# A change to a kernel

A Trainium2 kernel in raw Bass. Each change is traced through the code before it is run; then its result is given, and at the end why.

## The inputs

From the reference program:

~~~python
D_MODEL = 1024
BATCH = 1
SEQ = 512
DEPTH = 1
GRID_W = 64
CTX_LEN = 256
RET_HEADS = 4
RET_DK = D_MODEL // RET_HEADS
RET_DV = 2 * D_MODEL // RET_HEADS
RET_CHUNK = 128
DIFF_DH = 64
DIFF_HEADS = D_MODEL // (2 * DIFF_DH)
DIFF_DV = 2 * DIFF_DH
Q_BLOCK = 128
N_EXPERTS = 32
TOP_K = 4
D_FF = D_MODEL
SWIGLU_LIMIT = 7.0
SWIGLU_ALPHA = 1.702
MOE_BLOCK = 128
ROPE_BASE = 10000.0
EPS = 1e-6
RET_QK_W = RET_HEADS * RET_DK
RET_V_W = RET_HEADS * RET_DV
DIFF_QK_W = DIFF_HEADS * 2 * DIFF_DH
DIFF_V_W = DIFF_HEADS * DIFF_DV
IN_SPLITS = (RET_QK_W, RET_QK_W, RET_V_W, RET_V_W, DIFF_QK_W, DIFF_QK_W, DIFF_V_W, D_MODEL, D_MODEL)
IN_COLS = sum(IN_SPLITS)
kernel_name = "hybrid_retention_diffattn_moe_dit_block"
_drawn_inputs = setup_inputs
def setup_inputs(seed: int = 0) -> dict:
    key = jax.random.key(seed)
    ks = jax.random.split(key, 32)
    f32 = jnp.float32
    nrm = lambda k, shape, s: jax.random.normal(k, shape, f32) * s
    decay_base = jnp.asarray(np.log(2.0 ** (5 + np.arange(RET_HEADS)) - 1.0), f32)
    return {
        "x": nrm(ks[0], (BATCH, SEQ, D_MODEL), 1.0),
        "c": nrm(ks[1], (BATCH, D_MODEL), 1.0),
        "ctx": nrm(ks[2], (BATCH, CTX_LEN, D_MODEL), 1.0),
        "c_ctx": nrm(ks[3], (D_MODEL,), 1.0),
        "norm1_g": 1.0 + nrm(ks[4], (DEPTH, D_MODEL), 0.1),
        "norm2_g": 1.0 + nrm(ks[5], (DEPTH, D_MODEL), 0.1),
        "w_mod": nrm(ks[6], (DEPTH, D_MODEL, 6 * D_MODEL), 0.5 * D_MODEL ** -0.5),
        "b_mod": nrm(ks[7], (DEPTH, 6 * D_MODEL), 0.02),
        "w_in": nrm(ks[8], (DEPTH, D_MODEL, IN_COLS), D_MODEL ** -0.5),
        "ret_decay_logit": decay_base[None, None, :] + nrm(ks[9], (DEPTH, 2, RET_HEADS), 0.1),
        "ret_norm_g": 1.0 + nrm(ks[10], (DEPTH, RET_HEADS, RET_DV), 0.1),
        "diff_q_norm_g": 1.0 + nrm(ks[11], (DEPTH, DIFF_DH), 0.1),
        "diff_k_norm_g": 1.0 + nrm(ks[12], (DEPTH, DIFF_DH), 0.1),
        "diff_lambda": nrm(ks[13], (DEPTH, 4, DIFF_DH), 0.1),
        "diff_norm_g": 1.0 + nrm(ks[14], (DEPTH, DIFF_DV), 0.1),
        "w_br_ret": nrm(ks[15], (DEPTH, RET_V_W, D_MODEL), RET_V_W ** -0.5),
        "w_br_diff": nrm(ks[16], (DEPTH, DIFF_V_W, D_MODEL), DIFF_V_W ** -0.5),
        "w_out": nrm(ks[17], (DEPTH, D_MODEL, D_MODEL), D_MODEL ** -0.5),
        "router_w": nrm(ks[18], (DEPTH, D_MODEL, N_EXPERTS), D_MODEL ** -0.5),
        "router_b": nrm(ks[19], (DEPTH, N_EXPERTS), 0.01),
        "exp_w1": nrm(ks[20], (DEPTH, N_EXPERTS, D_MODEL, 2 * D_FF), D_MODEL ** -0.5),
        "exp_b1": nrm(ks[21], (DEPTH, N_EXPERTS, 2 * D_FF), 0.02),
        "exp_w2": nrm(ks[22], (DEPTH, N_EXPERTS, D_FF, D_MODEL), D_FF ** -0.5),
        "exp_b2": nrm(ks[23], (DEPTH, N_EXPERTS, D_MODEL), 0.02),
    }
def setup_inputs(seed=0):
    import zlib
    import numpy as np
    out = dict(_drawn_inputs(seed))
    spreads = {}
    factors = {'ret_norm_g': 3.147,
     'diff_q_norm_g': 5.822,
     'diff_k_norm_g': 6.012,
     'diff_lambda': 8.0,
     'diff_norm_g': 2.776,
     'router_b': 4.099,
     'exp_b1': 8.0,
     'exp_b2': 8.0}
    for name, (base, spread) in spreads.items():
        noise = np.random.default_rng([zlib.crc32(name.encode()), seed]).standard_normal(out[name].shape)
        drawn = base * np.exp(spread * noise) if base else spread * noise
        out[name] = __import__('jax').numpy.asarray(drawn.astype(out[name].dtype))
    for name, factor in factors.items():
        out[name] = (out[name] * factor).astype(out[name].dtype)
    return out
~~~

## The kernel

This version passes the check below. Parts that the changes do not touch are left out, as marked.

~~~python
from contextlib import ExitStack
import concourse.bass as bass
from concourse import mybir
F32 = mybir.dt.float32
F32R = mybir.dt.float32r
BF16 = mybir.dt.bfloat16
I32 = mybir.dt.int32
U32 = mybir.dt.uint32
ALU = mybir.AluOpType
ACT = mybir.ActivationFunctionType
AX = mybir.AxisListType
P = 128
D = 1024
KC = D // P
L = 512
LT = L // P
C = 256
CT = C // P
T = L + C
TT = T // P
COL = 512
KH = 4
# ... lines 23 to 27 left out
DK = D // RET_HEADS
# ... lines 29 to 31 left out
DH = 64
HG = 4
# ... lines 34 to 37 left out
ALPHA = 1.702
# ... lines 39 to 52 left out
C_ID = 0
# ... lines 54 to 58 left out
C_IOTA = C_ROPE_D + LT * 2 * DH
# ... lines 60 to 70 left out
A_PROB = 0
A_AT = 3072
A_OY, A_DV, A_DQT, A_DKT = 4608, 5632, 8704, 10752
# ... lines 74 to 79 left out
A_BSRC, A_BR = 1024, 0
A_GAP = 13312
A_RT = 15872
A_EW = 10240
A_XG, A_Y, A_GS, A_TH, A_AC = 0, 1024, 2048, 3072, 9216
MOD_A = 2 * D // COL
MOD_BEFORE = {3: (4, 5, 6), 4: (7,), 5: (8,), 6: (9,), 7: (10,)}
def mod_bank(c):
    return c if c < MOD_A else 6 + c % 2
# ... lines 89 to 94 stand in the diff
    return j if isinstance(i, int) and i == 0 else i * MOE_N - (MOE_N - FIRST) + j
def rounds(i, j):
    return j // ERAW if isinstance(i, int) and i == 0 else i * (MOE_N // ERAW) + (j - (MOE_N - FIRST)) // ERAW
def gb_bank(n):
    return (6, 7, 2, 3, 4, 5)[n % 6]
def raw_slot(i, j):
    return j % ERAW if isinstance(i, int) and i == 0 else (j - (MOE_N - FIRST)) % ERAW
class Steps:
    def __init__(self, eng, sem, base=0):
        self.eng, self.sem, self.base, self.k = eng, sem, base, 0
    def did(self, ins):
        ins.then_inc(self.sem, 1)
        self.k += 1
    def wait(self):
        self.eng.wait_ge(self.sem, self.base + self.k)
def build(nc, a, scratch):
    mod_d, h2_d, list_d, acc_d, accr_d = scratch
    ctx = ExitStack()
    with ctx:
        def sb(name, shape, dt=F32):
            return ctx.enter_context(nc.sbuf_tensor(name, shape, dt))
        def sem(name):
            return ctx.enter_context(nc.semaphore(name))
        cst = sb("cst", [P, N_CONST])
        raw = sb("raw", [P, NRAW, KH, COL])
        whi = sb("whi", [P, NSPL, KH, COL], F32R)
        wlo = sb("wlo", [P, NSPL, KH, COL], F32R)
        hhi = sb("hhi", [P, KC, T], F32R)
        hlo = sb("hlo", [P, KC, T], F32R)
        yhi = sb("yhi", [P, KH, L], F32R)
        ylo = sb("ylo", [P, KH, L], F32R)
        ar = sb("ar", [P, A_WORDS])
        cc = sb("cc", [P, KC, 2])
        ct = sb("ct", [P, KC, 2])
        mcols = sb("mcols", [P, 5, KC])
        ones = sb("ones", [P, 16])
        ss = sb("ss", [P, 16])
        sm = sb("sm", [P, 16])
        rs = sb("rs", [P, 16])
        rs2 = sb("rs2", [P, 8])
        half = sb("half", [P, 16])
        hsc = sb("hsc", [P, RET_HEADS, 8])
        hs = sb("hs", [P, 8])
        gqk = sb("gqk", [P, 2, DH])
        dng = sb("dng", [P, 1])
        lam = sb("lam", [P, 8])
        nmx = sb("nmx", [P, 2, 2])
# ... lines 142 to 148 stand in the diff
            n = 1
            for s in shape:
                n *= s
            v = ar[:, off:off + n]
            if len(shape) == 1:
                return v
            names = "abc"[:len(shape)]
            return v.rearrange("p (%s) -> p %s" % (" ".join(names), " ".join(names)),
                               **{names[k]: shape[k] for k in range(len(shape) - 1)})
        ps = ctx.enter_context(nc.psum_tensor("ps", [P, 8, 512], F32))
        psf = ps[:, :, :].rearrange("p b n -> p (b n)")
        ident = cst[:, C_ID:C_ID + P]
# ... lines 161 to 229 left out
        p_done = sem("p_done")
        a_done = sem("a_done")
        at_turned = sem("at_turned")
        at_out = sem("at_out")
        ov_done = sem("ov_done")
        ob_out = sem("ob_out")
        ob_sum = sem("ob_sum")
        ob_rstd = sem("ob_rstd")
        yd_done = sem("yd_done")
        yd_turned = sem("yd_turned")
        yd_hi = sem("yd_hi")
        yd_lo = sem("yd_lo")
        bd_done = sem("bd_done")
# ... lines 243 to 348 left out
        def act_gate(act, hi, used, base, done, after=None):
            per = 0
            for cg in range(2):
# ... lines 352 to 354 left out
                for f in range(4):
# ... lines 356 to 358 left out
                    act.activation(F(A_TMP if base == GA0 else A_OY, 2, 512)[:, c % 2, :], ps[:, c, :],
                                   ACT.Tanh, scale=0.5).then_inc(gg_tanh, 1)
# ... lines 361 to 364 left out
        def bias_thirds(dve, tl, bias, c):
# ... lines 366 to 369 left out
            cols = slice(c * 1024, (c + 1) * 1024)
# ... lines 371 to 381 left out
        def dve_gate(dve, lo, base, done, summed=None, low=None):
# ... lines 383 to 385 left out
            for cg in range(2):
                lo(base, per, 0, 2 * cg + 1)
                lo(base, per, 0, 2 * cg + 2)
                for f in range(4):
# ... lines 390 to 396 left out
                    V.scalar_tensor_tensor(out=acc[:, c, :],
                                           in0=F(A_TMP if base == GA0 else A_OY, 2, 512)[:, c % 2, :], scalar=1.0,
                                           in1=acc[:, c, :], op0=ALU.add, op1=ALU.mult).then_inc(gg_out, 1)
# ... lines 400 to 406 left out
        def _(sp):
# ... lines 408 to 431 left out
            def ret_head(h, js):
                for j in js:
                    if j < 2:
                        load(w_in[:, bass.ds(h * DK + (RQ, RK)[j], DK)].rearrange("(k p) n -> p k n", p=P),
                             RET0, RET_N, h, j, cols=DK)
# ... lines 437 to 463 left out
            for off, src in ((A_GFB, mod_d[0:1, 5 * D:6 * D]), (A_GAB, mod_d[0:1, 2 * D:3 * D]),
                             (A_A2B, mod_d[0:1, 4 * D:5 * D]), (A_SH2B, mod_d[0:1, 3 * D:4 * D]),
                             (A_HT, a["norm2_g"])):
                sp.dma_start(F(off, D), src.broadcast_to((P, D))).then_inc(vec2, 16)
# ... lines 468 to 476 left out
            sp.dma_start(rb[:, :], a["router_b"].broadcast_to((P, N_EXPERTS))).then_inc(rw_loaded, 16)
# ... lines 478 to 533 left out
        def _(pool):
            st = Steps(pool, pool_pre)
            pool.dma_start(cst[:, :], a["consts"]).then_inc(s_const, 16)
            pool.dma_start(F(A_BMOD, 6 * D)[0:2, :], a["b_mod"].broadcast_to((2, 6 * D))).then_inc(s_bmod, 16)
            pool.dma_start(mcols[:, 4, :], a["norm1_g"].rearrange("o (k p) -> p (o k)", p=P),
                           allow_slow_non_contiguous=True).then_inc(s_small, 16)
            pool.dma_start(lgx[:, :], a["ret_decay_logit"].rearrange("o n -> o n").broadcast_to((P, 8))).then_inc(s_small, 16)
# ... lines 541 to 543 left out
            pool.dma_start(gqk[:, 0, :], a["diff_q_norm_g"].broadcast_to((P, DH))).then_inc(s_small, 16)
            pool.dma_start(gqk[:, 1, :], a["diff_k_norm_g"].broadcast_to((P, DH))).then_inc(s_small, 16)
            pool.dma_start(dng[:, :], a["diff_norm_g"].rearrange("o p -> p o"),
                           allow_slow_non_contiguous=True).then_inc(s_small, 16)
            pool.dma_start(lamt[:, :, :].rearrange("p a b -> p (a b)"),
                           a["diff_lambda"].broadcast_to((P, 4 * DH))).then_inc(s_small, 16)
# ... lines 550 to 571 left out
            rstd(ss[:, 0:TT], TT, D, st).then_inc(x_rstd, 1)
# ... lines 573 to 576 left out
            with pool.Fori(0, RET_HEADS) as h:
                pool.wait_ge(o_sq, at(h, LT, LT))
                rstd(ss[:, 0:LT], LT, DV, Steps(pool, pool_r, h)).then_inc(o_rstd, 1)
# ... lines 580 to 582 left out
            with pool.Fori(0, GROUPS) as g:
                for t in range(LT + TT):
# ... lines 585 to 590 left out
                    rstd(ss[:, 0:8], 8, DH, Steps(pool, pool_d, at(g, PD, t)), out=rs[:, 0:8] if t % 2 else rs2[:, 0:8]).then_inc(q_rstd, 1)
                for t in range(LT):
                    pool.wait_ge(ob_sum, at(g, LT, t + 1))
                    rstd(ss[:, 8:12], HG, 2 * DH, Steps(pool, pool_d, at(g, PD, LT + TT + t)),
                         out=rs[:, 8:12]).then_inc(ob_rstd, 1)
            pool.wait_ge(m_lo, KC)
            pool.memset(allone, 1.0).then_inc(ones_made, 1)
            for t in range(LT):
                pool.wait_ge(n2_sq, t + 1)
                rstd(ss[:, t:t + 1], 1, D, Steps(pool, pool_t, t), out=rs[:, t:t + 1], m0=t).then_inc(n2_rstd, 1)
# ... lines 601 to 616 left out
            pool.tensor_copy(sel[0:96, :], eye3[:, 0:1].broadcast_to((96, P))).then_inc(sel_ready, 1)
# ... lines 618 to 641 left out
            def scatter(i):
                pool.wait_ge(y_out, i * 2 + 2)
                hold()
                pool.indirect_dma_start(acc_d, bass.IndirectOffsetOnAxis(ap=cur[:, 0:1], axis=0),
                                        F(A_Y, D), None, compute_op=ALU.add).then_inc(y_added, 16)
# ... lines 647 to 669 left out
        def _(act):
            def hi(base, per, i, j):
# ... lines 672 to 675 left out
                act.activation(whi[:, j % NSPL, :, :], raw[:, s, :, :], ACT.Copy).then_inc(hi_made, 1)
# ... lines 677 to 681 left out
            act.activation(ct[:, :, :], cc[:, :, :], ACT.Tanh, scale=0.5).then_inc(c_tanh, 1)
# ... lines 683 to 685 left out
            for t in range(TT):
# ... lines 687 to 689 left out
                act.activation(F(A_SQ, D), F(A_X, TT, D)[:, t, :], ACT.Square,
                               accum_out=ss[:, t:t + 1]).then_inc(x_sq, 1)
# ... lines 692 to 698 left out
            for k in range(KC):
                act.wait_ge(h_turned, k + 1)
                act.activation(hhi[:, k, 0:L], ps[:, 2 * (k % 3), :], ACT.Identity,
                               bias=mcols[:, 0, k:k + 1], scale=mcols[:, 1, k:k + 1]).then_inc(h_hi, 1)
                act.activation(hhi[:, k, L:T], ps[:, 2 * (k % 3) + 1, 0:C], ACT.Identity,
                               bias=mcols[:, 2, k:k + 1], scale=mcols[:, 3, k:k + 1]).then_inc(h_hi, 1)
# ... lines 705 to 711 left out
            with act.Fori(0, RET_HEADS) as h:
# ... lines 713 to 715 left out
                act.activation(F(A_DEC, 1536)[:, WIN:WIN + 640], cst[:, C_WIN + 256:C_WIN + WIN], ACT.Exp,
                               scale=hs[:, 0:1], bias=hs[:, 2:3]).then_inc(r_exp, 1)
                act.activation(F(A_TMP, 1024)[:, 0:640], cst[:, C_WIN + 256:C_WIN + WIN], ACT.Exp,
                               scale=hs[:, 1:2], bias=hs[:, 3:4]).then_inc(r_exp, 1)
# ... lines 720 to 723 left out
                for f in range(4):
                    act.activation(rawqk[:, f, :], ps[:, f, :], ACT.Copy,
                                   scale=DK ** -0.5 if f < 2 else 1.0).then_inc(qk_out, 1)
                act.activation(F(A_KT, 2, T)[:, :, L:T], ps[:, 4, :].rearrange("p (c n) -> p c n", c=2),
                               ACT.Copy).then_inc(qk_out, 1)
# ... lines 729 to 731 left out
                for t in range(TT):
                    act.activation(F(A_V, TT, DV)[:, t, :], ps[:, (5 + t) % 8, :], ACT.Copy).then_inc(v_out, 1)
# ... lines 734 to 736 left out
                for t in range(LT):
                    act.activation(F(A_GATE, LT, DV)[:, t, :], ps[:, 3 + t, :], ACT.Tanh,
                                   scale=0.5).then_inc(g_tanh, 1)
                for t in range(LT):
# ... lines 741 to 743 left out
                    act.activation(F(A_TMP, L), ps[:, (5 + t) % 8, :], ACT.Square,
                                   accum_out=ss[:, t:t + 1]).then_inc(o_sq, 1)
                for c in range(4):
                    act.wait_ge(yt_done, at(h, LT, LT))
                    act.activation(yhi[:, c, :], ps[:, 1 + c, :], ACT.Identity,
                                   scale=hs[:, 4 + c:5 + c]).then_inc(yt_hi, 1)
# ... lines 750 to 754 left out
            with act.Fori(0, GROUPS) as g:
# ... lines 756 to 758 left out
                rawt = F(A_PROB, TT, 512)
                def tile_out(n, bank):
                    act.activation(rawt[:, n % TT, :], ps[:, bank, :], ACT.Copy).then_inc(q_raw, 1)
# ... lines 762 to 767 left out
                for t in range(TT):
                    n = LT + t
                    if n >= TT:
                        q = n - TT
                        act.wait_ge(q_turned, at(g, LT + TT, q + 1))
                        act.activation(F(A_DQT, HG, L)[:, :, q * P:(q + 1) * P],
                                       ps[:, 2 + q % 2, :].rearrange("p (c n) -> p c n", c=HG),
                                       ACT.Copy).then_inc(q_out, 1)
                    tile_out(n, (4 + t) % 8)
                def k_turned(t):
                    act.wait_ge(q_turned, at(g, LT + TT, LT + t + 1))
                    act.activation(F(A_DKT, HG, T)[:, :, t * P:(t + 1) * P],
                                   ps[:, 2 + t % 2, :].rearrange("p (c n) -> p c n", c=HG),
                                   ACT.Copy).then_inc(q_out, 1)
# ... lines 782 to 787 left out
                for t in range(TT):
                    act.activation(F(A_DV, TT, 512)[:, t, :], ps[:, (4 + t) % 8, :],
                                   ACT.Copy).then_inc(dv_out, 1)
                k_turned(TT - 1)
                hi(*B, 7)
                NU = LT * HG
                def softmax(u, s):
                    act.wait_ge(mx_done, at(g, NU, u + 1))
                    act.activation(F(A_PROB, 2, 2, T)[:, u % 2, s, :],
                                   psf[:, (u % 2) * 1536 + s * T:(u % 2) * 1536 + (s + 1) * T],
                                   ACT.Exp, bias=nmx[:, u % 2, s:s + 1],
# ... lines 799 to 830 stand in the diff
            act.wait_ge(accr_stored, 16)
            act.dma_start(F(A_ACC2, 4096), accr_d).then_inc(accr_back, 16)
            def merged_high(c):
                act.wait_ge(m_sum, c + 1)
                if c == KH:
                    act.wait_ge(w_used, OUT0 - RET0)
                act.activation(mhi[c], F(A_ACC, KC, L)[:, c, :], ACT.Copy, scale=0.5).then_inc(m_hi, 1)
            act_gate(act, hi, used, GB0, 8, merged_high)
            for j in range(2, 4):
                hi(OUT0, 0, 0, j)
            for t in range(LT):
# ... lines 842 to 844 left out
                act.activation(F(A_ACC2, D), F(A_XN, LT, D)[:, t, :], ACT.Square,
                               accum_out=ss[:, t:t + 1]).then_inc(n2_sq, 1)
            act.wait_ge(n2_sq, LT)
            def gate_exp(t):
                act.wait_ge(g_arg, t + 1)
                act.activation(gate[:, t, :], topv[:, t, 4:8], ACT.Exp,
                               accum_out=gsum[:, t, 0:1]).then_inc(g_exp, 1)
            for t in range(LT):
                for q in range(2):
                    act.wait_ge(h2_turned, 2 * t + q + 1)
                    act.activation(F(A_H2T, KC, L)[:, 4 * q:4 * q + 4, t * P:(t + 1) * P],
                                   ps[:, q, :].rearrange("p (c n) -> p c n", c=4), ACT.Copy).then_inc(h2_out, 1)
# ... lines 857 to 859 left out
            def hi_e(i, j):
# ... lines 861 to 866 left out
                act.activation(e_whi[j % ESPL], e_raw[s], ACT.Copy).then_inc(e_hi, 1)
            xthi = yhi[:, 0:2, :].rearrange("p a (k n) -> p (a k) n", n=P)
            acthi = ylo[:, 0:2, :].rearrange("p a (k n) -> p (a k) n", n=P)
            def x_high(n):
                for q in range(2):
                    act.wait_ge(xt_turned, n * 2 + q + 1)
                    act.activation(xthi[:, 4 * q:4 * q + 4, :], ps[:, q, :].rearrange("p (c n) -> p c n", c=4),
                                   ACT.Copy).then_inc(xt_hi, 1)
            def tanh(i, hf):
                act.wait_ge(glu_min, i * 2 + hf + 1)
                act.activation(F(A_TH, 2, COL)[:, hf, :], F(A_GS, 2, COL)[:, hf, :], ACT.Tanh,
                               scale=0.5 * ALPHA).then_inc(glu_tanh, 1)
            def act_high(i):
                for hf in range(2):
                    act.wait_ge(act_turned, i * 2 + hf + 1)
                    act.activation(acthi[:, 4 * hf:4 * hf + 4, :], ps[:, hf, :].rearrange("p (c n) -> p c n", c=4),
                                   ACT.Copy, scale=0.5).then_inc(act_hi, 1)
            def give_y(i, last):
                act.wait_ge(cur_ready, i + 1)
                act.wait_ge(e_used, last + 1)
                for c in range(2):
                    act.activation(F(A_Y, D)[:, c * COL:(c + 1) * COL], ps[:, 6 + c, :], ACT.Copy,
                                   scale=cur[:, 1:2].bitcast(F32)).then_inc(y_out, 1)
# ... lines 890 to 903 left out
            act.activation(denseT, ps[0:N_EXPERTS, 1, :], ACT.Copy).then_inc(dense_out, 1)
            for t in range(LT):
                rows_out = F((A_Y, A_GS, A_TH, A_AC)[t], D)
                for c in range(2):
                    act.wait_ge(gb_done, 2 * LT if t == LT - 1 else 2 * t + c + 1)
                    act.activation(rows_out[:, c * COL:(c + 1) * COL], ps[:, gb_bank(2 * t + c), :],
                                   ACT.Copy).then_inc(gb_out, 1)
# ... lines 911 to 933 left out
        def _(dve):
# ... lines 935 to 958 left out
            V.tensor_reduce(lam[:, 0:2], lamt[:, 0:4:2, :], AX.X, ALU.add).then_inc(r_arg, 1)
# ... lines 960 to 995 left out
            def mod_row(c):
                dve.wait_ge(mod_used, 2 * c + 2)
                V.tensor_tensor(bm[0:2, c, :], ps[0:2, mod_bank(c), :], bm[0:2, c, :], ALU.add).then_inc(mod_rows, 1)
# ... lines 999 to 1007 left out
            V.scalar_tensor_tensor(out=mcols[:, 3, :], in0=mcols[:, 3, :], scalar=1.0, in1=mcols[:, 4, :],
                                   op0=ALU.add, op1=ALU.mult).then_inc(mod_vec, 1)
# ... lines 1010 to 1030 left out
            with dve.Fori(0, RET_HEADS) as h:
# ... lines 1032 to 1042 left out
                V.tensor_tensor(dec[:, 0:WIN], dec[:, 0:WIN], F(A_TMP, 1024)[:, 0:WIN], ALU.add).then_inc(r_head, 1)
# ... lines 1044 to 1053 left out
                for f in range(4):
# ... lines 1055 to 1057 left out
                    if f % 2 == 0:
                        cos = cst[:, c0:c0 + GRID_H].unsqueeze(2).broadcast_to((P, GRID_H, GRID_W))
                        sin = cst[:, c0 + GRID_H:c0 + 2 * GRID_H].unsqueeze(2).broadcast_to((P, GRID_H, GRID_W))
                    else:
                        b0 = c0 + 2 * GRID_H
                        cos = cst[:, b0:b0 + GRID_W].unsqueeze(1).broadcast_to((P, GRID_H, GRID_W))
                        sin = cst[:, b0 + GRID_W:b0 + 2 * GRID_W].unsqueeze(1).broadcast_to((P, GRID_H, GRID_W))
# ... lines 1065 to 1069 left out
                    dst = F(A_QT, 2, L)[:, f, :] if f < 2 else F(A_KT, 2, T)[:, f - 2, 0:L]
                    V.tensor_tensor(dst, tmp[:, 0, :], tmp[:, 1, :], ALU.add).then_inc(rope_done, 1)
# ... lines 1072 to 1075 left out
                for t in range(LT):
                    dve.wait_ge(g_tanh, at(h, LT, t + 1))
                    V.scalar_tensor_tensor(out=gt[:, t, :], in0=gt[:, t, :], scalar=1.0, in1=ps[:, 3 + t, :],
                                           op0=ALU.add, op1=ALU.mult).then_inc(g_out, 1)
# ... lines 1080 to 1088 left out
                for t in range(LT):
                    V.scalar_tensor_tensor(out=gt[:, t, :], in0=ps[:, (5 + t) % 8, :], scalar=rs[:, t:t + 1],
                                           in1=gt[:, t, :], op0=ALU.mult, op1=ALU.mult).then_inc(y_done, 1)
                for c in range(4):
                    dve.wait_ge(yt_hi, at(h, 4, c + 1))
                    V.scalar_tensor_tensor(out=ylo[:, c, :], in0=ps[:, 1 + c, :], scalar=hs[:, 4 + c:5 + c],
                                           in1=yhi[:, c, :].bitcast(F32), op0=ALU.mult,
                                           op1=ALU.subtract).then_inc(yt_lo, 1)
                for f in range(KC):
                    if f == 4:
                        lo(*B, 8)
                    branch_ready(*B, br_done, f)
                    V.tensor_tensor(acc[:, f, :], acc[:, f, :], ps[:, branch_bank(f), :], ALU.add).then_inc(br_out, 1)
                assert sr.k == RS, sr.k
            dve_gate(dve, lo, GA0, 0)
            sq = F(A_AT, 3, 512)
            with dve.Fori(0, GROUPS) as g:
# ... lines 1106 to 1112 stand in the diff
                lo(*B, 3)
                rawt = F(A_PROB, TT, 512)
                def norm_rope(n):
                    r = rawt[:, n % TT, :]
                    heads = lambda v: v.rearrange("p (g d) -> p g d", d=DH)
                    is_k, t = (0, n) if n < LT else (1, n - LT)
                    dve.wait_ge(q_raw, at(g, NQ, n + 1))
                    if n:
                        dve.wait_ge(q_ready, at(g, NQ, n))
                    dve.wait_ge(q_sq, at(g, NQ, n + 1))
                    V.tensor_reduce(ss[:, 0:8], heads(sq[:, 2, :]), AX.X, ALU.add).then_inc(q_sum, 1)
                    sd.did(V.tensor_tensor(heads(r), heads(r), gqk[:, is_k, :].unsqueeze(1).broadcast_to((P, 8, DH)),
                                           ALU.mult))
                    sd.wait()
                    if t < LT:
                        tab = cst[:, C_ROPE_D + t * 2 * DH:C_ROPE_D + (t + 1) * 2 * DH]
                        cos = tab[:, 0:DH].unsqueeze(1).broadcast_to((P, 8, DH))
                        V.tensor_tensor(heads(sq[:, 0, :]), heads(r), cos, ALU.mult)
                        halves = lambda v: v.rearrange("p (g s d) -> p g s d", s=2, d=16)
                        sin = tab[:, DH:2 * DH].rearrange("p (a s d) -> p a s d", s=2, d=16)
                        for hf in range(2):
                            for ax in range(2):
                                pick = lambda v, s: v.rearrange("p (g x s d) -> p g x s d", x=2, s=2, d=16)[:, :, ax, s, :]
                                sd.did(V.tensor_tensor(pick(sq[:, 1, :], hf), pick(r, 1 - hf),
                                                       sin[:, ax, hf, :].unsqueeze(1).broadcast_to((P, 8, 16)),
                                                       ALU.mult))
                        sd.wait()
                        sd.did(V.tensor_tensor(r, sq[:, 0, :], sq[:, 1, :], ALU.add))
                        sd.wait()
                    dve.wait_ge(q_rstd, at(g, NQ, n + 1))
                    V.tensor_tensor(heads(r), heads(r), (rs if n % 2 else rs2)[:, 0:8].unsqueeze(2).broadcast_to((P, 8, DH)),
# ... lines 1144 to 1154 left out
                def biggest(u):
                    dve.wait_ge(s_done, at(g, NU, u + 1))
                    s0 = (u % 2) * 1536
                    V.tensor_reduce(nmx[:, u % 2, :], psf[:, s0:s0 + 2 * T].rearrange("p (s n) -> p s n", s=2),
                                    AX.X, ALU.max, negate=True).then_inc(mx_done, 1)
                def combine(u):
                    pr = F(A_PROB, 2, 2, T)[:, u % 2]
                    r = rd[:, u // HG % 2, u % HG, :]
                    dve.wait_ge(p_done, at(g, 2 * NU, 2 * u + 2))
                    sd.did(V.reciprocal(r, den[:, u % 2, :]))
                    sd.wait()
                    sd.did(V.scalar_tensor_tensor(out=ratio[:, u % 2, :], in0=r[:, 1:2], scalar=den[:, u % 2, 0:1],
                                                  in1=lam[:, 5:6], op0=ALU.mult, op1=ALU.mult))
# ... lines 1168 to 1199 stand in the diff
                        lo(*B, 8)
                    branch_ready(*B, bd_done, f)
                    V.tensor_tensor(acc[:, f, :], acc[:, f, :], ps[:, branch_bank(f), :], ALU.add).then_inc(bd_out, 1)
                assert sd.k == DS, sd.k
            tl = Steps(dve, tail)
            acc2 = F(A_ACC2, KC, L)
            def merged(c):
                if c == 0:
                    dve.wait_ge(accr_back, 16)
                dve.wait_ge(gg_out, KC + c + 1)
                V.tensor_tensor(acc[:, c, :], acc[:, c, :], acc2[:, c, :], ALU.add).then_inc(m_sum, 1)
# ... lines 1211 to 1223 left out
            tl.did(V.scalar_tensor_tensor(out=F(A_A2B, D), in0=F(A_A2B, D), scalar=1.0, in1=F(A_HT, D),
                                          op0=ALU.add, op1=ALU.mult))
            def new_x(c, t):
# ... lines 1227 to 1232 left out
                tmpx = cst[:, (C_WIN, C_ROPE_D)[t % 2]:(C_WIN, C_ROPE_D)[t % 2] + COL]
                if 4 * c + t >= 2:
                    dve.wait_ge(xn_done, 4 * c + t - 1)
                tl.did(V.tensor_tensor(tmpx, ps[:, 4 * c + t, :], F(A_GAB, D)[:, c * COL:(c + 1) * COL], ALU.mult))
                tl.wait()
                V.tensor_tensor(xn[:, t, c * COL:(c + 1) * COL], xn[:, t, c * COL:(c + 1) * COL], tmpx,
                                ALU.add).then_inc(xn_done, 1)
            def norm2(t):
# ... lines 1241 to 1245 left out
                tl.did(V.scalar_tensor_tensor(out=ht, in0=xn[:, t, :], scalar=rs[:, t:t + 1], in1=F(A_A2B, D),
                                              op0=ALU.mult, op1=ALU.mult))
                tl.wait()
                V.tensor_tensor(ht, ht, F(A_SH2B, D), ALU.add).then_inc(n2_done, 1)
# ... lines 1250 to 1283 left out
            def place(t):
# ... lines 1285 to 1292 left out
                for n in range(n0, n1):
                    tl.wait()
                    tl.did(V.tensor_tensor_reduce(out=junk32[:, :], in0=onehot[:, n, :], in1=ps[:, 4 + t, 0:N_EXPERTS],
                                                  scale=1.0, scalar=0.0, op0=ALU.mult, op1=ALU.add,
                                                  accum_out=slot[:, n:n + 1]))
                tl.wait()
                V.scalar_tensor_tensor(out=lrow[:, n0:n1], in0=slot[:, n0:n1], scalar=float(N_EXPERTS),
                                       in1=topf[:, t, 0:TOP_K], op0=ALU.mult, op1=ALU.add).then_inc(route_ready, 1)
# ... lines 1301 to 1322 left out
            V.tensor_scalar(count_i[0:1, 0:1], ps[0:1, 0, 2 * (OVER + 2):2 * (OVER + 2) + 1], float(N_EXPERTS), None,
                            ALU.add).then_inc(items_ready, 1)
# ... lines 1325 to 1353 left out
            def activate(i, between):
                ms = lambda k: i * MS + k
                dve.wait_ge(e_used, chunk(i, FIRST - 1) + 1)
                for hf in range(2):
                    V.tensor_scalar(gs[:, hf, :], ps[:, 2 + hf, :], LIMIT, None, ALU.min).then_inc(glu_min, 1)
                between()
                for hf in range(2):
                    V.tensor_scalar(ac[:, hf, :], ps[:, 4 + hf, :], -LIMIT, LIMIT, ALU.max, ALU.min).then_inc(moe_step, 1)
                for hf in range(2):
                    dve.wait_ge(glu_tanh, i * 2 + hf + 1)
                    V.scalar_tensor_tensor(out=gs[:, hf, :], in0=th[:, hf, :], scalar=1.0, in1=gs[:, hf, :],
                                           op0=ALU.add, op1=ALU.mult).then_inc(moe_step, 1)
                for hf in range(2):
                    dve.wait_ge(moe_step, ms(3 + hf))
                    V.scalar_tensor_tensor(out=ac[:, hf, :], in0=ac[:, hf, :], scalar=1.0,
                                           in1=gs[:, hf, :], op0=ALU.add, op1=ALU.mult).then_inc(act_done, 1)
            def act_low(i):
                for hf in range(2):
                    dve.wait_ge(act_hi, i * 2 + hf + 1)
# ... lines 1373 to 1404 left out
            for t in range(LT):
# ... lines 1406 to 1409 left out
                V.tensor_tensor(xn[:, t, :], xn[:, t, :], s, ALU.add).then_inc(res_ready, 1)
        @block.tensor
        def _(pe):
            def mm(out, lhsT, rhs, start, stop, skip=False):
                return pe.matmul(out, lhsT, rhs, start=start, stop=stop, skip_group_check=skip)
# ... lines 1415 to 1443 left out
            def branch(base, per, i, done, ready):
                for jj in range(2):
                    j = 6 + jj
                    split_ready(base, per, i, j)
                    order = [(f, kq) for kq in range(KH) for f in range(4)] if jj == 0 else \
                        [(f, kq) for f in range(4) for kq in range(KH)]
                    for f, kq in order:
                        if jj == 0 and f == 0:
                            ready(kq)
                        wh = whi[:, j % NSPL, kq, f * P:(f + 1) * P]
                        wl = wlo[:, j % NSPL, kq, f * P:(f + 1) * P]
                        o = ps[:, branch_bank(4 * jj + f), :]
                        mm(o, wh, yhi[:, kq, :], kq == 0, False)
                        mm(o, wh, ylo[:, kq, :], False, False)
                        last = mm(o, wl, yhi[:, kq, :], False, kq == KH - 1)
                        if kq == KH - 1:
                            last.then_inc(done if f < 3 else w_used, 1)
# ... lines 1461 to 1504 left out
            with pe.Fori(0, RET_HEADS) as h:
# ... lines 1506 to 1555 left out
                for t in range(LT):
                    pe.wait_ge(y_done, at(h, LT, t + 1))
                    for c in range(4):
                        last = pe.transpose(ps[:, 1 + c, t * P:(t + 1) * P],
                                            F(A_GATE, LT, DV)[:, t, c * P:(c + 1) * P], ident)
# ... lines 1561 to 1563 left out
                branch(*B, br_done, row_ready)
                pe.wait_ge(br_out, at(h, KC, 8))
            gates(GA0, lambda c: None)
            with pe.Fori(0, GROUPS) as g:
                B = (DIFF0, DIFF_N, g)
                NQ, NU = LT + TT, LT * HG
# ... lines 1570 to 1576 left out
                def turn(n):
# ... lines 1578 to 1580 left out
                    for c in range(HG):
                        last = pe.transpose(ps[:, 2 + (n % 2), c * P:(c + 1) * P],
                                            F(A_PROB, TT, 512)[:, n % TT, c * P:(c + 1) * P], ident)
# ... lines 1584 to 1600 left out
                qT, kT = F(A_DQT, HG, L), F(A_DKT, HG, T)
                vv = F(A_DV, TT, 512)
                def scores(u):
                    qt, c = u // HG, u % HG
                    s0 = (u % 2) * 3
                    for s in range(2):
                        q = qT[s * DH:(s + 1) * DH, c, qt * P:(qt + 1) * P]
                        k = kT[s * DH:(s + 1) * DH, c, :]
                        cuts = ((512, 768), (0, 512)) if s == 0 else ((256, 768), (0, 256))
                        for n, (k0, k1) in enumerate(cuts):
                            col = s * T + k0
                            if s == 1 and n == 1:
                                pe.wait_ge(s_middle, at(g, NU, u + 1))
                            last = mm(psf[:, s0 * 512 + col:s0 * 512 + col + k1 - k0], q, k[:, k0:k1], True, True)
                            if s == 0 and n == 0:
                                last.then_inc(s_middle, 1)
# ... lines 1617 to 1659 stand in the diff
            def half_ready(c):
                pe.wait_ge(m_lo, KH if c == 0 else KC)
            proj_tokens(OUT0, 0, 0, 0, LT, lambda t: t, half=half_ready, xh=mhi, xl=mlo)
            proj_tokens(OUT0, 0, 0, 2, LT, lambda t: 4 + t, xh=mhi, xl=mlo, tile_done=xp_done)
            tri = cst[:, C_TRI:C_TRI + P]
            pe.wait_ge(pool_pre, 1)
            def places(t):
                pe.wait_ge(m_ready, t + 1)
                if t == 0:
                    pe.wait_ge(ones_made, 1)
                for s in range(t):
                    mm(ps[:, 4 + t, 0:N_EXPERTS], allone, mask3[:, s, 0:32], s == 0, False)
                mm(ps[:, 4 + t, 0:N_EXPERTS], tri, mask3[:, t, 0:32], t == 0, True).then_inc(pos_done, 1)
            pe.wait_ge(rw_loaded, 32)
            for t in range(LT):
# ... lines 1675 to 1677 left out
                for q in range(2):
                    if t:
                        pe.wait_ge(h2_out, 2 * (t - 1) + q + 1)
                    for c in range(4):
                        k = 4 * q + c
                        last = pe.transpose(ps[:, q, c * P:(c + 1) * P],
                                            F(A_HT, 2, D)[:, t % 2, k * P:(k + 1) * P], ident)
# ... lines 1685 to 1688 left out
                for k in range(KC):
                    last = mm(ps[:, 2 + t % 2, 0:N_EXPERTS], F(A_H2T, KC, L)[:, k, t * P:(t + 1) * P], rw[:, k, :],
# ... lines 1691 to 1695 left out
            for t in range(LT):
                last = mm(ps[0:96, 0, 0:1], mask3[:, t, :], ones[:, 0:1], t == 0, t == LT - 1)
            last.then_inc(cnt_done, 1)
            pe.wait_ge(flag_ready, 1)
            mm(ps[0:96, 0, 0:1], tri[0:96, 0:96], small[0:96, 0:1], True, True).then_inc(opos_done, 1)
            pe.wait_ge(oh_ready, 1)
            oh = small[0:96, 8:8 + OVER + 2]
            mm(ps[0:1, 0, 0:OVER + 2], cst[0:96, C_CODE:C_CODE + 1], oh, True, True)
            mm(ps[0:1, 0, OVER + 2:2 * OVER + 4], cst[0:96, C_EXP:C_EXP + 1], oh, True, True)
            mm(ps[0:1, 0, 2 * OVER + 4:2 * OVER + 5], small[0:96, 0:1], ones[0:96, 0:1], True, True).then_inc(items_done, 1)
            xthi = yhi[:, 0:2, :].rearrange("p a (k n) -> p (a k) n", n=P)
            xtlo = yhi[:, 2:4, :].rearrange("p a (k n) -> p (a k) n", n=P)
            acthi = ylo[:, 0:2, :].rearrange("p a (k n) -> p (a k) n", n=P)
            actlo = ylo[:, 2:4, :].rearrange("p a (k n) -> p (a k) n", n=P)
            bias = F(A_BIAS, 1024).bitcast(BF16)
            def turn_x():
                for q in range(2):
                    for c in range(4):
                        k = 4 * q + c
                        last = pe.transpose(ps[:, q, c * P:(c + 1) * P], F(A_XG, D)[:, k * P:(k + 1) * P], ident)
# ... lines 1716 to 1724 left out
            def up(i):
                pe.wait_ge(sel_ready, i + 1)
                for kk in range(KC):
                    pe.wait_ge(e_lo, chunk(i, kk) + 1)
                    for b in range(4):
                        o = ps[:, 2 + b, :]
                        cols = slice(b * COL, (b + 1) * COL)
# ... lines 1732 to 1740 left out
            def down(i, at_i, j0):
                pe.wait_ge(act_lo, i * 2 + 2)
                pe.wait_ge(y_out, i * 2 + 2)
                for k in range(MOE_N - FIRST):
                    j = j0 + k
                    pe.wait_ge(e_lo, chunk(at_i, j) + 1)
                    for q in range(2):
                        kk = 2 * k + q
                        for c in range(2):
                            o = ps[:, 6 + c, :]
                            cols = slice(q * D + c * COL, q * D + (c + 1) * COL)
# ... lines 1752 to 1855 left out
~~~

## The check

Each version is built for the chip and then run in the instruction-level simulator with its race detector on. The run must end, and the outputs must be finite and agree with the reference within bounds. A version can fail by a data race, a semaphore race, a deadlock, NaN or inf, wrong values, a read of memory that it has not written, or a refusal by the build. The simulator fills memory that was never written with NaN and refuses most reads of bytes that still belong to an earlier tile.

## Change 1, to the kernel above

~~~diff
--- before.py
+++ after.py
@@ -89,6 +89,8 @@
 def branch_bank(c):
     return (5 + c) % 8
 TURN_K = (1, 2, 3, 4, 5)
+TURN0 = 6 * COL
+HEAD0 = TURN0 + T
 def at(i, per, k):
     return i * per + k
 def chunk(i, j):
@@ -142,7 +144,6 @@
         den = sb("den", [P, 2, 2])
         rd = sb("rd", [P, 2, HG, 2])
         ratio = sb("ratio", [P, 2, 1])
-        yscale = sb("yscale", [P, HG])
         sel = sb("sel", [P, P], BF16)
         small = sb("small", [P, 32])
         def F(off, *shape):
@@ -799,32 +800,29 @@
                                    accum_out=den[:, u % 2, s:s + 1]).then_inc(p_done, 1)
                 def turned_out(u):
                     act.wait_ge(at_turned, at(g, NU, u + 1))
-                    act.activation(F(A_AT, 2, T)[:, u % 2, :], psf[:, (u % 2) * 1536:(u % 2) * 1536 + T],
-                                   ACT.Copy).then_inc(at_out, 1)
-                def out_squares(qt):
-                    act.wait_ge(ov_done, at(g, NU, HG * qt + HG))
-                    for c in range(HG):
-                        ins = act.activation(F(A_OY, 2, 512)[:, 0, c * P:(c + 1) * P], ps[:, 6 + qt % 2, c * P:(c + 1) * P],
-                                             ACT.Square, scale=rd[:, qt % 2, c, 0:1], accum_out=ss[:, 8 + c:9 + c])
-                    ins.then_inc(ob_sum, 1)
-                def y_high(qt):
-                    act.wait_ge(yd_turned, at(g, LT, qt + 1))
-                    act.activation(yhi[:, :, qt * P:(qt + 1) * P],
-                                   ps[:, 6 + qt % 2, :].rearrange("p (c n) -> p c n", c=HG),
-                                   ACT.Identity, scale=dng[:, 0:1]).then_inc(yd_hi, 1)
+                    act.activation(F(A_AT, 2, T)[:, u % 2, :], psf[:, TURN0:TURN0 + T], ACT.Copy).then_inc(at_out, 1)
+                def head_out(u):
+                    qt, c = u // HG, u % HG
+                    act.wait_ge(ov_done, at(g, NU, u + 1))
+                    act.activation(F(A_DQT, HG, L)[:, c, qt * P:(qt + 1) * P],
+                                   psf[:, HEAD0 + u % 2 * P:HEAD0 + (u % 2 + 1) * P], ACT.Copy,
+                                   scale=rd[:, qt % 2, c, 0:1]).then_inc(ob_out, 1)
+                def y_high(c):
+                    act.wait_ge(yd_turned, at(g, HG, c + 1))
+                    act.activation(yhi[:, c, :], ps[:, 1 + c, :], ACT.Identity, scale=dng[:, 0:1]).then_inc(yd_hi, 1)
                 softmax(0, 0)
                 softmax(0, 1)
                 for u in range(NU):
-                    turned_out(u)
                     if u + 1 < NU:
                         softmax(u + 1, 0)
                         softmax(u + 1, 1)
-                    if u % HG == 0 and u:
-                        out_squares(u // HG - 1)
-                    if u % HG == 3 and u > HG:
-                        y_high(u // HG - 1)
-                out_squares(LT - 1)
-                y_high(LT - 1)
+                    if u >= 2:
+                        head_out(u - 2)
+                    turned_out(u)
+                head_out(NU - 2)
+                head_out(NU - 1)
+                for c in range(HG):
+                    y_high(c)
                 hi(*B, 8)
                 hi(*B, 9)
             act.wait_ge(bd_out, KC * GROUPS)
@@ -1106,7 +1104,7 @@
                 B = (DIFF0, DIFF_N, g)
                 NQ = LT + TT
                 NU = LT * HG
-                DS = 8 * 6 + 2 * 1 + 2 * NU + LT
+                DS = 8 * 6 + 2 * 1 + 2 * NU
                 sd = Steps(dve, d_step, g * DS)
                 lo(*B, 1)
                 lo(*B, 2)
@@ -1168,32 +1166,40 @@
                     sd.wait()
                     V.scalar_tensor_tensor(out=pr[:, 0, :], in0=pr[:, 1, :], scalar=ratio[:, u % 2, :], in1=pr[:, 0, :],
                                            op0=ALU.mult, op1=ALU.add).then_inc(a_done, 1)
+                oy = F(A_DQT, HG, L)
+                def squares(u):
+                    qt, c = u // HG, u % HG
+                    o = oy[:, c, qt * P:(qt + 1) * P]
+                    dve.wait_ge(ob_out, at(g, NU, u + 1))
+                    ins = V.tensor_tensor_reduce(out=F(A_OY, HG, P)[:, c, :], in0=o, in1=o, scale=1.0, scalar=0.0,
+                                                 op0=ALU.mult, op1=ALU.add, accum_out=ss[:, 8 + c:9 + c])
+                    if c == HG - 1:
+                        ins.then_inc(ob_sum, 1)
                 def out_tile(qt):
-                    heads = lambda v: v.rearrange("p (g d) -> p g d", d=2 * DH)
                     dve.wait_ge(ob_rstd, at(g, LT, qt + 1))
-                    if qt:
-                        dve.wait_ge(yd_turned, at(g, LT, qt))
-                    sd.did(V.tensor_tensor(yscale[:, :], rs[:, 8:12], rd[:, qt % 2, :, 0:1].rearrange("p g o -> p (g o)"),
-                                           ALU.mult))
-                    sd.wait()
-                    V.tensor_tensor(heads(F(A_OY, 2, 512)[:, 1, :]), heads(ps[:, 6 + qt % 2, :]),
-                                    yscale[:, :].unsqueeze(2).broadcast_to((P, HG, 2 * DH)), ALU.mult).then_inc(yd_done, 1)
-                def y_low(qt):
-                    dve.wait_ge(yd_hi, at(g, LT, qt + 1))
-                    cols = lambda v: v[:, :, qt * P:(qt + 1) * P]
-                    V.scalar_tensor_tensor(out=cols(ylo), in0=ps[:, 6 + qt % 2, :].rearrange("p (c n) -> p c n", c=HG),
-                                           scalar=dng[:, 0:1], in1=cols(yhi).bitcast(F32), op0=ALU.mult,
+                    o = oy[:, :, qt * P:(qt + 1) * P]
+                    V.tensor_tensor(o, o, rs[:, 8:12].unsqueeze(2).broadcast_to((P, HG, 2 * DH)),
+                                    ALU.mult).then_inc(yd_done, 1)
+                def y_low(c):
+                    dve.wait_ge(yd_hi, at(g, HG, c + 1))
+                    V.scalar_tensor_tensor(out=ylo[:, c, :], in0=ps[:, 1 + c, :], scalar=dng[:, 0:1],
+                                           in1=yhi[:, c, :].bitcast(F32), op0=ALU.mult,
                                            op1=ALU.subtract).then_inc(yd_lo, 1)
+                biggest(0)
+                biggest(1)
                 for u in range(NU):
-                    biggest(u)
                     combine(u)
-                    if u % HG == 2 and u > HG:
+                    if u + 2 < NU:
+                        biggest(u + 2)
+                    if u % HG == HG - 1 and u > HG:
                         out_tile(u // HG - 1)
-                    if u % HG == 0 and u > HG:
-                        y_low(u // HG - 2)
-                y_low(LT - 2)
+                    if u >= 3:
+                        squares(u - 3)
+                for u in range(NU - 3, NU):
+                    squares(u)
                 out_tile(LT - 1)
-                y_low(LT - 1)
+                for c in range(HG):
+                    y_low(c)
                 dve.wait_ge(acc_zeroed, 1)
                 for f in range(KC):
                     if f == 4:
@@ -1617,43 +1623,48 @@
                     last.then_inc(s_done, 1)
                 def turn_probs(u):
                     pe.wait_ge(a_done, at(g, NU, u + 1))
-                    s0 = (u % 2) * 1536
+                    if u:
+                        pe.wait_ge(at_out, at(g, NU, u))
                     for m in range(TT):
-                        last = pe.transpose(psf[:, s0 + m * P:s0 + (m + 1) * P],
+                        last = pe.transpose(psf[:, TURN0 + m * P:TURN0 + (m + 1) * P],
                                             F(A_PROB, 2, 2, T)[:, u % 2, 0, m * P:(m + 1) * P], ident)
                     last.then_inc(at_turned, 1)
                 def values(u):
-                    qt, c = u // HG, u % HG
+                    c = u % HG
                     pe.wait_ge(at_out, at(g, NU, u + 1))
                     for m in range(TT):
-                        last = mm(ps[:, 6 + qt % 2, c * P:(c + 1) * P], F(A_AT, 2, T)[:, u % 2, m * P:(m + 1) * P],
+                        last = mm(psf[:, HEAD0 + u % 2 * P:HEAD0 + (u % 2 + 1) * P],
+                                  F(A_AT, 2, T)[:, u % 2, m * P:(m + 1) * P],
                                   vv[:, m, c * P:(c + 1) * P], m == 0, m == TT - 1)
                     last.then_inc(ov_done, 1)
                 def turn_y(qt):
                     pe.wait_ge(yd_done, at(g, LT, qt + 1))
                     for c in range(HG):
-                        last = pe.transpose(ps[:, 6 + qt % 2, c * P:(c + 1) * P],
-                                            F(A_OY, 2, 512)[:, 1, c * P:(c + 1) * P], ident)
-                    last.then_inc(yd_turned, 1)
+                        last = pe.transpose(ps[:, 1 + c, qt * P:(qt + 1) * P],
+                                            F(A_DQT, HG, L)[:, c, qt * P:(qt + 1) * P], ident)
+                        if qt == LT - 1:
+                            last.then_inc(yd_turned, 1)
                 pe.wait_ge(q_out, at(g, NQ, NQ))
                 pe.wait_ge(dv_out, at(g, TT, TT))
                 scores(0)
                 scores(1)
                 for u in range(NU):
+                    if u + 2 < NU:
+                        pe.wait_ge(p_done, at(g, 2 * NU, 2 * u + 2))
+                        scores(u + 2)
+                    if u == NU - 1:
+                        pe.wait_ge(p_done, at(g, 2 * NU, 2 * NU))
+                        turn_y(0)
+                        turn_y(1)
                     turn_probs(u)
-                    if u >= 1:
-                        if (u - 1) % HG == 0 and u - 1 >= 2 * HG:
-                            pe.wait_ge(yd_lo, at(g, LT, (u - 1) // HG - 1))
+                    if u:
                         values(u - 1)
-                    if u % HG == 3 and u > HG:
-                        turn_y(u // HG - 1)
-                    if u + 2 < NU:
-                        pe.wait_ge(at_out, at(g, NU, u + 1))
-                        scores(u + 2)
+                turn_y(2)
                 values(NU - 1)
-                turn_y(LT - 1)
-                pe.wait_ge(yd_lo, at(g, LT, LT))
-                branch(*B, bd_done, lambda c: None)
+                turn_y(3)
+                def head_ready(c):
+                    pe.wait_ge(yd_lo, at(g, HG, c + 1))
+                branch(*B, bd_done, head_ready)
                 pe.wait_ge(bd_out, at(g, KC, 8))
             gates(GB0, lambda c: None)
             pe.wait_ge(gg_out, 12)
~~~

### Trace

1. Hunks in order.
   - Constants: TURN0 = 6*512 = 3072, HEAD0 = 3072+768 = 3840. The buffer `yscale` goes.
   - ACT: `turned_out` reads psf[3072:3840]. `head_out` replaces `out_squares`, reading psf[3840 + (u%2)*128 ...] into A_DQT and incrementing ob_out. `y_high` goes per c, from bank 1+c. The loop is reordered.
   - DVE: DS drops LT. `squares` is new and increments ob_sum. `out_tile` works in place in A_DQT. `y_low` goes per c. `biggest` runs two ahead.
   - PE: `turn_probs` writes TURN0 and waits on at_out. `values` writes HEAD0. `turn_y` writes banks 1 to 4. `scores(u + 2)` moves ahead and waits on p_done. The branch gains `head_ready`.

2. PSUM map. A bank is 512 fp32 words.
   - Scores hold words 0..1535 (banks 0-2) or 1536..3071 (banks 3-5).
   - The turn region 3072..3839 is all of bank 6 plus bank 7 columns 0..255.
   - Heads take 3840..3967 (even u) and 3968..4095 (odd u), which are bank 7 columns 256..511.
   - No matmul output crosses a bank: transposes m=0..3 lie in bank 6, and m=4,5 in bank 7.
   - Bank 7 thus has two uses, and both are written by PE and read by ACT.

3. DVE step count. `combine` calls `sd.did` twice per u, giving 2*NU. The removed `yscale` product was the only `did` in `out_tile`, so DS loses LT. `assert sd.k == DS` agrees.

4. Does the new order deadlock?
   - Start: PE runs scores(0), scores(1). DVE runs biggest(0), biggest(1), and ACT runs softmax(0). combine(0) sees p_done 2. PE sees p_done 2, runs scores(2), and turn_probs(0) gets a_done 1. ACT does softmax(1), then turned_out(0). PE trip 1 has p_done 4, a_done 2 and at_out 1, then values(0). ACT trip 2 needs ov_done 1 for head_out(0), which is supplied.
   - Middle, DVE u=6: squares(3) needs ob_out 4, from head_out(3) in ACT trip 5, after values(3) in PE trip 4. softmax(6) in that ACT trip needs mx_done 7, set by biggest(6) at DVE u=4.
   - Last: turn_y(1) needs yd_done 2, from out_tile(1) at DVE u=11. turn_y(2) needs out_tile(2) at u=15, whose squares(11) at u=14 needs head_out(11) from ACT trip 13. values(15) needs at_out 16. The chain ends.

5. Slot reuse in SBUF.
   - A_PROB: softmax(u+1) overwrites the slot of u-1 after `act.wait_ge(at_turned, at(g, NU, u + 1))` of the trip before, so turn_probs(u-1) is done.
   - A_AT: turned_out(u) overwrites the slot read by values(u-2). head_out(u-2), just ahead of it on ACT, waits ov_done u-1.
   - nmx: biggest(u+2) follows combine(u), which waited for both softmax halves of u.
   - rd: combine(u+8) needs p_done of u+8, issued on ACT after head_out(u).

6. A_DQT still holds queries. Does head_out(u) overwrite a query in use? It writes (c, qt), read only by scores(u), which precedes values(u) on PE by the s_done, a_done and at_out chain. Other columns are untouched. The block is F32 and 2048 words, up to A_DKT at 10752, so shape and space hold.

7. Statistics. squares(4) at DVE u=7 comes after out_tile(0), which waits `ob_rstd`, so Pool has read ss[:, 8:12] first. For qt=1, squares(7) is at u=10, and out_tile(1) at u=11 precedes squares(8). At the end squares(13..15) precede out_tile(3). Normalising rd*x by its own squares is the same arithmetic as before.

8. Tail banks. turn_y(0) and turn_y(1) write banks 1-4 after p_done 2*NU, so every score has been consumed. yd_turned rises once per c, and only for the last qt. y_high(c) reads bank 1+c while PE has moved to bank 2+c; y_low(c) follows yd_hi. The branch writes banks 5, 6, 7, 0 first, and banks 1-4 only after yd_lo has reached 4.

9. Byte hazards in the turn region. turn_probs(u) waits `at_out` u, so turned_out(u-1) has read the region. values(u) writes the parity head_out(u-2) read; it waits at_out u+1, and turned_out(u) follows head_out(u-2) in ACT's FIFO. Bytes are ordered.

10. Are the banks ordered too? The Trainium skill's PSUM page says a TensorE write and a ScalarE read in one bank and quadrant collide even at disjoint columns, and that the hardware does not arbitrate. At PE trip u=1:
   - turn_probs(1) ends with `last.then_inc(at_turned, 1)`, at_turned = 2.
   - PE goes straight to `values(u - 1)`, values(0), whose wait is at_out >= 1. turn_probs(1) already waited for that, so it holds nothing back.
   - values(0) writes bank 7 columns 256..383, six matmuls over all 128 partitions.
   - ACT, released by the same at_turned = 2, runs turned_out(1), reading psf[3072:3840], which includes bank 7 columns 0..255.
   
   Neither side waits for the other. The same holds at u=8 and u=15 (at u=15 values(14) runs beside turned_out(15)).

11. A second pair. head_out(u-2) reads bank 7 columns 256 or above. PE's turn_probs(u) waits only at_out >= u, met by turned_out(u-1), which precedes head_out(u-2) on ACT. So transposes m=4,5 can write bank 7 during that read. Only ov_done orders head_out(u-2) after values(u-2); nothing holds turn_probs(u) back.

12. Did the old form have this? It turned into banks 0-1 or 3-4 by parity, and put values in bank 6+qt%2, while `out_squares` read the other of banks 6 and 7. Packing the heads beside the tail of the turned probabilities brings the conflict in.

13. has_written. The six matmuls of one values call are consecutive on PE, so no other start in bank 7 splits the group. Transposes do not accumulate here. Values would be right.

14. Weighing. Waits, counts, SBUF reuse and arithmetic close. The open fault is bank 7: PE's values(u-1) against ACT's turned_out(u), released together from u=1 on, with turn_probs(u) against head_out(u-2) behind it. The bytes are disjoint, so the forecast rests on the race check counting bank conflicts. A data race of the PSUM bank kind is expected in the first group.

Verdict before the run: it fails with a data race (chance of passing: 24 in 100).

### Result

The version failed with a data race.

~~~text
PsumBankConflict: PSUM bank conflict (core 0): Activation READ(ps) and the earlier PE WRITE(ps) both use PSUM bank 7, partitions 0-31, and nothing orders them: the earlier instruction is PE instruction #2922 and engine Activation is only synchronized with PE instructions through #2916.
Prior Instruction I-5565 :  PE Matmult out=[dt.float32@ps_set+3840:[[4096, 128], [1, 128]]] in=[dt.float32@ar_set+8192:[[17920, 128], [1, 128]], dt.float32@ar_set+3712:[[17920, 128], [1, 128]]] start_tensor_calc=False stop_tensor_calc=True tile_size=(128, 128) tile_position=(0, 0)  update:S[ov_done]++1
Current Instruction I-1608 : ACT Activation wait:S[at_turned]>=R[Activation_tmp_1593] out=[dt.float32@ar_set+3840:[[17920, 128], [1, 768]]] in=[dt.float32@ps_set+3072:[[4096, 128], [1, 768]], 0, 1, 0] func=ActivationFunctionType.Copy  update:S[at_out]++1
~~~

## Trying a fix

Steps 10 and 11 found it: PE #2922 is the sixth `values` matmul (3840, c = 0); ACT I-1608, `turned_out`, is synchronized through #2916, before all six. Repair must order `values` and `turn_probs` against both ACT reads; step 11's pair also occurs at the tail with `head_out(NU - 2)`.

~~~diff
--- before.py
+++ after.py
@@ -804,5 +804,5 @@
                 def head_out(u):
                     qt, c = u // HG, u % HG
-                    act.wait_ge(ov_done, at(g, NU, u + 1))
+                    act.wait_ge(ov_done, at(g, NU, min(u + 2, NU)))
                     act.activation(F(A_DQT, HG, L)[:, c, qt * P:(qt + 1) * P],
                                    psf[:, HEAD0 + u % 2 * P:HEAD0 + (u % 2 + 1) * P], ACT.Copy,
@@ -817,4 +817,5 @@
                         softmax(u + 1, 0)
                         softmax(u + 1, 1)
+                    act.wait_ge(at_turned, at(g, NU, u + 1))
                     if u >= 2:
                         head_out(u - 2)
@@ -1657,7 +1658,7 @@
                         turn_y(0)
                         turn_y(1)
-                    turn_probs(u)
                     if u:
                         values(u - 1)
+                    turn_probs(u)
                 turn_y(2)
                 values(NU - 1)
~~~

PE now writes `values(u - 1)`, then `turn_probs(u)`; `at_turned` releases both ACT reads, and `at_out` releases the next PE writes. At the tail, `head_out(NU - 2)` waits for `values(NU - 1)`. No step count changes. The added waits could close a cycle, but `squares(u - 3)` needs only `turn_probs(u - 1)`, fed by `combine(u - 1)`, already past. A fault hidden in the output tail or left-out lines remains possible. Chance of passing: 85 in 100.

The patched version passed the check.

The run confirms that the check reports no conflict once bank 7 is ordered; the patched version was not run on a chip, and no run tested any hunk alone. The patch cures the fault, giving up the overlaps on bank 7: `turned_out(u)` with `values(u - 1)`, and `head_out(u - 2)` with `values(u - 1)` and `turn_probs(u)`. "Step 11's pair" is not the tail pair: at the tail it is `values(NU - 1)` that can meet `head_out(NU - 2)`. "needs only `turn_probs(u - 1)`" leaves out the tail: there `squares(NU - 2)` needs `values(NU - 1)`, which stands behind `turn_y(2)` on PE, and that is fed by `out_tile(2)`, already past on DVE.

## Why change 1 failed

The deciding rule is in the Trainium skill's PSUM page: a TensorE write and a ScalarE read in one bank and quadrant collide even at disjoint columns, and nothing arbitrates. Before the change, the turned row and the heads lay in different banks, and the squares of one query tile were read from one of banks 6 and 7 while the next tile's values went to the other. A chip would be harmed: error 1004 and wrong data when they overlap (not run).

The trace in hindsight. Step 10 decided it, and the message confirms a pair of the form it gives.

Step 11's second pair, `turn_probs(u)` against `head_out(u - 2)`, was not reported, but the code supports it: only `a_done` u+1, which the step leaves out, and `at_out` u were awaited, and both rest on ACT work ahead of `head_out(u - 2)`. The trace leaves out a third pair: `values(u - 1)` against the same read, which lies in the other head slot of bank 7. The patched version orders both pairs, as the `at_turned` wait now stands before `head_out(u - 2)`; at the tail, the wait of `head_out(NU - 2)` for `ov_done` NU does it.

Step 14's doubt, whether bank conflicts on disjoint bytes count, is settled by the message. Steps 4 to 8 stayed largely untested in the failing run, which stopped there; the patched version ran to the end with the same buffers, but with another order on PE and more waits on ACT.

To carry over. When PSUM regions are repacked so that two of them share a bank, check every access by one of PE, ACT and DVE against every access by the other two to that bank in the same 32-partition quadrant, reads against reads included and not only at the same columns, and find the wait that orders each pair, in a loop also across trips.
